# A change to a kernel

A Trainium2 kernel in Tile. Each change is traced through the code before it is run; then its result is given, and at the end why.

## The inputs

From the reference program:

~~~python
D_MODEL = 2048
BATCH = 1
SEQ = 256
DEPTH = 1
D_MIX = D_MODEL
D_SSD = D_MIX // 2
SSD_HEAD_DIM = 64
SSD_HEADS = D_SSD // SSD_HEAD_DIM
SSD_GROUPS = 2
SSD_HEADS_PER_GROUP = SSD_HEADS // SSD_GROUPS
SSD_STATE = 128
SSD_CONV = 5
SSD_CHUNK = 128
SSD_CONV_DIM = D_SSD + 2 * SSD_GROUPS * SSD_STATE
D_POOL = D_MIX - D_SSD
POOL_WINDOWS = (2, 4, 8, 16)
POOL_GROUPS = len(POOL_WINDOWS)
POOL_GROUP_DIM = D_POOL // POOL_GROUPS
D_IN_PROJ = D_SSD + SSD_CONV_DIM + 2 * SSD_HEADS + D_POOL
D_FF = 5632
FFN_CONV = 3
D_PLE = 256
EPS = 1e-6
F32 = jnp.float32
DEPTH_2 = 2
N_MIXERS = 2
N_FOX_LAYERS = (DEPTH_2 + 1) // 2
N_RET_LAYERS = DEPTH_2 // 2
FOX_HEAD_DIM = 128
FOX_HEADS = D_MODEL // FOX_HEAD_DIM
FOX_WIDTH = FOX_HEADS * FOX_HEAD_DIM
FOX_BLOCK = 128
FOX_IN_COLS = 4 * FOX_WIDTH + FOX_HEADS
RET_QK_DIM = 256
RET_HEADS = D_MODEL // RET_QK_DIM
RET_V_DIM = 2 * RET_QK_DIM
RET_QK_WIDTH = RET_HEADS * RET_QK_DIM
RET_V_WIDTH = RET_HEADS * RET_V_DIM
RET_CHUNK = 128
def setup_inputs(seed=0):
    out = dict(first_inputs(seed))
    for name, value in second_inputs(seed + 1).items():
        if name != "x":
            out[name + "_2"] = value
    return out
def setup_inputs(seed=0):
    import zlib
    import numpy as np
    out = dict(_drawn_inputs(seed))
    spreads = {}
    factors = {'mix_norm_pre': 2.675,
     'mix_norm_post': 3.727,
     'ssd_conv_b': 3.243,
     'ssd_norm': 5.015,
     'ffn_norm_pre': 3.505,
     'ffn_norm_post': 4.981,
     'ffn_conv_b': 5.13,
     'ple_norm_pre': 8.0,
     'ple_norm_post': 5.334,
     'fox_q_gain_2': 8.0,
     'fox_k_gain_2': 8.0,
     'ssd_d': 4.978}
    for name, (base, spread) in spreads.items():
        noise = np.random.default_rng([zlib.crc32(name.encode()), seed]).standard_normal(out[name].shape)
        drawn = base * np.exp(spread * noise) if base else spread * noise
        out[name] = __import__('jax').numpy.asarray(drawn.astype(out[name].dtype))
    for name, factor in factors.items():
        out[name] = (out[name] * factor).astype(out[name].dtype)
    return out
~~~

## The kernel

This version passes the check below. Parts that the changes do not touch are left out, as marked.

~~~python
from collections import deque
from contextlib import ExitStack
import numpy as np
import concourse.bass as bass
import concourse.tile as tile
from concourse import mybir
from concourse._compat import with_exitstack
F32 = mybir.dt.float32
F32R = mybir.dt.float32r
AF = mybir.ActivationFunctionType
ALU = mybir.AluOpType
AX = mybir.AxisListType
P = 128
S = 256
D = 2048
NSLOT = 25
NTEMP = 8
NTINY = 14
MAXPAIR = 7
SCHED = [
    ("D0", 0), ("B0", 4), ("A0", 8), ("X0", 8), ("S0", 10), ("S1", 11), ("T0", 11), ("Y0", 12), ("Y1", 12),
    ("S2", 13), ("X1", 13), ("S3", 14), ("Y2", 14), ("S4", 14), ("Y3", 15), ("T1", 15), ("S5", 16), ("S6", 17),
# ... lines 23 to 26 left out
OUT_ORDER = ((2, 0), (3, 0), (2, 1), (3, 1), (0, 0), (0, 1), (1, 0), (1, 1), (2, 2), (3, 2), (0, 2), (1, 2))
LIVE = [
# ... lines 29 to 41 left out
DFF = 5632
ALPHA = 4.0 ** 0.25
def constants():
# ... lines 45 to 69 left out
    decay = np.transpose(dec, (1, 0, 2)).reshape(P, 8 * S).astype(np.float32)
    return {"c_base": c0.astype(np.float32), "c_ssd": c1, "c_rope": rope, "c_decay": decay}
class Stream:
    def __init__(self, k, order):
        self.k, self.order = k, order
        self.raw, self.pair = {}, {}
        self.nload = self.nsplit = self.ndone = 0
        self.live = []
        for n, v in LIVE:
            self.live += [v] * n
        self.live += [LIVE[-1][1]] * (len(order) + 16 - len(self.live))
    def _load(self):
        i = self.nload
        key, parts, kt, n = self.order[i]
        r = self.k.slot([P, kt, n], F32, "raw")
        for dst, src in parts:
            self.k.nc.sync.dma_start(dst(r), src)
        self.raw[i] = r
        self.nload += 1
    def _split(self):
        i = self.nsplit
        if i not in self.raw:
            self._load()
        key, parts, kt, n = self.order[i]
        r = self.raw.pop(i)
        if kt == 16:
            w = self.k.slot([P, kt, 64], F32R, "few")
            if n < 32:
                self.k.nc.vector.tensor_scalar(w[:, :, n : 32], r, 0.0, None, op0=ALU.mult)
            self.k.nc.scalar.activation(w[:, :, :n], r, AF.Copy)
            self.k.nc.vector.tensor_sub(w[:, :, 32 : 32 + n], r, w[:, :, :n].bitcast(F32))
            self.pair[i] = (w, None)
            self.nsplit += 1
            return
        hi = self.k.slot([P, kt, n], F32R, "hi")
        lo = self.k.slot([P, kt, n], F32R, "lo")
        self.k.nc.scalar.activation(hi, r, AF.Copy)
        self.k.nc.vector.tensor_sub(lo, r, hi.bitcast(F32))
        self.pair[i] = (hi, lo)
        self.nsplit += 1
    def fits(self, pairs, raws):
        d = self.ndone
        for t in range(d, d + max(pairs, 1) + 1):
            if self.live[t] + 2 * max(d + pairs - t, 0) + raws + (0 if t < d + pairs else 2) > NSLOT:
                return False
        return True
    def split_fine(self):
        key, parts, kt, n = self.order[0]
        r = self.raw.pop(0)
        hi = self.k.slot([P, kt, n], F32R, "hi")
        lo = self.k.slot([P, kt, n], F32R, "lo")
        self.pair[0] = (hi, lo)
        self.nsplit += 1
        for q in range(kt):
            self.k.nc.scalar.activation(hi[:, q], r[:, q], AF.Copy)
            self.k.nc.vector.tensor_sub(lo[:, q], r[:, q], hi[:, q].bitcast(F32))
            yield
    def pump(self, most=99):
        n = len(self.order)
        while True:
            pairs, raws = self.nsplit - self.ndone, self.nload - self.nsplit
            if self.nload < n and raws < 3 and self.fits(pairs, raws + 1):
                self._load()
            elif most and self.nsplit < n and raws and pairs < MAXPAIR and self.fits(pairs + 1, raws):
                self._split()
                most -= 1
            elif self.nload < n and raws < 4 and self.fits(pairs, raws + 1):
                self._load()
            else:
                return
    def get(self, key, ahead=0, most=2):
        i = self.ndone + ahead
        assert self.order[i][0] == key, (self.order[i][0], key)
        while self.nsplit <= i:
            self._split()
        self.pump(most)
        return self.pair[i]
    def done(self):
        del self.pair[self.ndone]
        self.ndone += 1
class Kern:
    def __init__(self, ctx, tc, a, out):
        self.tc, self.nc, self.a, self.out = tc, tc.nc, a, out
        self.ctx = ctx
        self.pool = ctx.enter_context(tc.tile_pool(name="sb", bufs=1))
        self.psp = ctx.enter_context(tc.tile_pool(name="ps", bufs=8, space=bass.MemoryType.PSUM))
        self.n = 0
        self.fill = deque()
        self.left = 0
        self.later = []
    def nm(self, s):
        self.n += 1
        return f"{s}_{self.n}"
    def slot(self, shape, dt, name):
        return self.pool.tile(shape, dt, name=self.nm(name), tag="slot", bufs=NSLOT)
    def temp(self, shape, name="t", dt=F32):
        return self.pool.tile(shape, dt, name=self.nm(name), tag="temp", bufs=NTEMP)
    def tiny(self, shape, name="q"):
        return self.pool.tile(shape, F32, name=self.nm(name), tag="tiny", bufs=NTINY)
    def keep(self, shape, name, dt=F32):
        return self.pool.tile(shape, dt, name=name, tag=name)
    def ps(self, shape, name="ps"):
        return self.psp.tile(shape, F32, name=self.nm(name), tag="ps")
    def mm(self, o, l, r, start, stop):
        self.nc.tensor.matmul(o, l, r, start=start, stop=stop, skip_group_check=True)
    def tr(self, o, i):
        k = i.shape[0]
        self.nc.tensor.transpose(o, i, self.ident[:k, :k])
    def act(self, o, i, f, **kw):
        self.nc.scalar.activation(o, i, f, **kw)
    def stt(self, o, x, s, y, op0, op1):
        self.nc.vector.scalar_tensor_tensor(o, x, s, y, op0=op0, op1=op1)
    def rstd(self, o, ssum, scale, eps):
        self.act(o, ssum, AF.Sqrt, scale=scale, bias=eps)
        self.nc.vector.reciprocal(o, o)
    def softplus(self, v, n):
        nc = self.nc
        w, u, s, q, r = (self.tiny([P, n], "sp") for _ in range(5))
        self.stt(w, v, -1.0, v, ALU.mult, ALU.max)
        self.act(u, w, AF.Exp, scale=-1.0)
        nc.vector.tensor_scalar(w, u, 2.0, None, op0=ALU.add)
        nc.vector.reciprocal(w, w)
        nc.vector.tensor_mul(s, u, w)
        nc.vector.tensor_mul(q, s, s)
        nc.vector.tensor_scalar(w, q, 1.0 / 19.0, None, op0=ALU.mult)
        for d in (17, 15, 13, 11, 9, 7, 5, 3):
            self.stt(w, w, 1.0 / d, q, ALU.add, ALU.mult)
        self.stt(w, w, 1.0, s, ALU.add, ALU.mult)
        nc.vector.tensor_scalar(r, v, 0.0, None, op0=ALU.max)
        self.stt(r, w, 2.0, r, ALU.mult, ALU.add)
        return r
    def fillers(self, fs, pieces):
        self.fill.extend(fs)
        self.left = pieces
    def defer(self, ticks, f):
        self.later.append([ticks, f])
    def tick(self):
        now = [f for n, f in self.later if n <= 1]
        self.later = [[n - 1, f] for n, f in self.later if n > 1]
        for f in now:
            f()
        if self.fill:
            n = -(-len(self.fill) // max(self.left, 1))
            for _ in range(n):
                self.fill.popleft()()
            self.left -= 1
    def drain(self):
        while self.fill:
            self.fill.popleft()()
    def part_a(self, ps, toks, hi, lo, xs, n, first, last, mid=None):
        kt = len(xs)
        for t in toks:
            o = ps[t][:, :n]
            c = slice(t * P, (t + 1) * P)
            for q in range(kt):
                self.mm(o, xs[q][0][:, c], hi[:, q, :n], first and q == 0, False)
                self.mm(o, xs[q][0][:, c], lo[:, q, :n], False, False)
            if mid:
                mid()
            for q in range(kt):
                self.mm(o, xs[q][1][:, c], hi[:, q, :n], False, last and q == kt - 1)
    def unit_a(self, keys, x, evac, n=512, phased=0, between=None, mid=None):
        W = self.W
        ps = [self.ps([P, 512], "pa") for _ in range(2)]
        m = len(keys)
        np_ = m - phased
        for i in range(np_):
            hi, lo = W.get(keys[i], most=0 if between and not phased and i == 0 else 2)
            self.part_a(ps, (0,), hi, lo, x(i), n, i == 0, i == m - 1)
            if between and not phased and i == 0:
                between()
            self.part_a(ps, (1,), hi, lo, x(i), n, i == 0, i == m - 1)
            W.done()
            if i < m - 1:
                self.tick()
        if phased:
            for j in range(phased):
                i = np_ + j
                hi, lo = W.get(keys[i], ahead=j)
                self.part_a(ps, (0,), hi, lo, x(i), n, i == 0, i == m - 1)
                if j == 0:
                    self.tick()
            evac(0, ps[0])
            if between:
                between()
            for j in range(phased):
                i = np_ + j
                hi, lo = W.pair[W.ndone]
                self.part_a(ps, (1,), hi, lo, x(i), n, i == 0, i == m - 1, mid if j == phased - 1 else None)
                W.done()
                if j < phased - 1:
                    W.pump()
            evac(1, ps[1])
            W.pump(1)
        else:
            W.pump(1)
            evac(0, ps[0])
            self.tick()
            self.defer(1, lambda: evac(1, ps[1]))
            W.pump(1)
            return
        self.tick()
    def unit_b(self, keys, x, evac, nt=4):
        W = self.W
        ps = [self.ps([P, 2, S], "pb") for _ in range((nt + 1) // 2)]
        m = len(keys)
        for i in range(m):
            hi, lo = W.get(keys[i])
            xs = x(i)
            for q in range(len(xs)):
                xh, xl = xs[q]
                for j in range(nt):
                    o = ps[j // 2][:, j % 2]
                    c = slice(j * P, (j + 1) * P)
                    f = i == 0 and q == 0
                    e = i == m - 1 and q == len(xs) - 1
                    self.mm(o, hi[:, q, c], xh, f and j % 2 == 0, False)
                    self.mm(o, hi[:, q, c], xl, False, False)
                    self.mm(o, lo[:, q, c], xh, False, e)
            W.done()
            if i < m - 1:
                self.tick()
        W.pump(1)
        evac(0, ps[0])
        self.tick()
        self.defer(1, lambda: evac(1, ps[1]))
        W.pump(1)
    def rows_b(self, key, x, m):
        W = self.W
        p = self.ps([P, 512], "pr")
        w, _ = W.get(key)
        for q in range(16):
            xh, xl = x(q // 4)[q % 4]
            self.mm(p[: 32 + m, :S], w[:, q, : 32 + m], xh, q == 0, False)
            self.mm(p[: 32 + m, :S], w[:, q, : 32 + m], xl, False, q == 15)
        W.done()
        W.pump()
        t = self.temp([P, S], "rows")
        self.act(t[: 32 + m], p[: 32 + m, :S], AF.Copy)
        return t
    def new_t(self, name):
        return [None] * 4
    def xk(self, xt):
        return lambda i: [(xt[i][:, 0, q], xt[i][:, 1, q]) for q in range(4)]
    def to_t(self, src, xt, t, step=None):
        for i in range(4):
            if step and i:
                next(step)
            p = self.ps([P, 4, P], "tp")
            for q in range(4):
                self.tr(p[:, q], src[:, (4 * i + q) * P : (4 * i + q + 1) * P])
            if xt[i] is None:
                xt[i] = self.slot([P, 2, 4, S], F32R, "xt")
            o = xt[i][:, :, :, t * P : (t + 1) * P]
            self.act(o[:, 0], p, AF.Copy)
            self.nc.vector.tensor_sub(o[:, 1], p, o[:, 0].bitcast(F32))
    def row(self, ap):
        r = self.slot([P, D], F32, "row")
        self.nc.sync.dma_start(r, ap.to_broadcast([P, D]))
        return r
    def evac_rms(self, y, ssq, g, u, t, p):
        c = slice(u * 512, (u + 1) * 512)
        j = self.temp([P, 512], "junk")
        self.act(j, p, AF.Square, accum_out=ssq[:, t, u : u + 1])
        self.nc.vector.tensor_mul(y[t][:, c], p, g[:, c])
    def rms_add(self, h, y, ssq, t):
        r = self.tiny([P, 1], "r")
        self.nc.vector.tensor_reduce(r, ssq[:, t], axis=AX.X, op=ALU.add)
        self.rstd(r, r, 1.0 / D, self.eps6)
        s2 = self.tiny([P, 2], "s2")
        for q in range(2):
            c = slice(q * 1024, (q + 1) * 1024)
            self.stt(h[t][:, c], y[t][:, c], r, h[t][:, c], ALU.mult, ALU.add)
            self.act(y[t][:, c], h[t][:, c], AF.Square, accum_out=s2[:, q : q + 1])
        return s2
    def rms_apply(self, y, h, s2, g, t):
        r = self.tiny([P, 1], "r")
        self.nc.vector.tensor_reduce(r, s2, axis=AX.X, op=ALU.add)
        self.rstd(r, r, 1.0 / D, self.eps6)
        for q in range(2):
            c = slice(q * 1024, (q + 1) * 1024)
            self.stt(y[t][:, c], h[t][:, c], r, g[:, c], ALU.mult, ALU.mult)
    def evac_ln(self, h, bn, u, t, p):
        c = slice(u * 512, (u + 1) * 512)
        self.stt(h[t][:, c], h[t][:, c], ALPHA, p, ALU.mult, ALU.add)
        self.nc.vector.bn_stats(bn[:, t, u], h[t][:, c])
    def ln_apply(self, h, bn, g, b, t, done=None):
        mv = self.tiny([P, 2], "mv")
        self.nc.vector.bn_aggr(mv, bn[:, t])
        r = self.tiny([P, 1], "r")
        self.rstd(r, mv[:, 1:2], 1.0, self.eps5)
        n = 512 if done and t else 1024
        for q in range(0, D, n):
            c = slice(q, q + n)
            self.stt(h[t][:, c], h[t][:, c], mv[:, 0:1], g[:, c], ALU.subtract, ALU.mult)
            self.stt(h[t][:, c], h[t][:, c], r, b[:, c], ALU.mult, ALU.add)
            if done:
                done(t, c)
    def plan(self):
        a = self.a
        order = []
        def mat(name, w, r0, c0, n=512):
            src = w[r0 : r0 + 512, c0 : c0 + n].rearrange("(k p) n -> p k n", p=P)
            order.append(((name, r0, c0), [(lambda r: r, src)], 4, n))
        def full(name, w, c0, rows=range(0, 2048, 512)):
            for r0 in rows:
                mat(name, w, r0, c0)
        w = a["w_in"][0]
        full("w_in", w, 2592)
        full("w_in", w, 2048)
        order.append(("dt", [(lambda r: r, w[:, 2560:2592].rearrange("(k p) n -> p k n", p=P))], 16, 32))
        for c0 in (1024, 1536, 3104, 0):
            full("w_in", w, c0)
        order.append(("pool", [(lambda r: r, a["pool_w"][0].rearrange("g (k p) n -> p (g k) n", p=P))], 8, 256))
        full("w_in", w, 512)
        w = a["w_out"][0]
        for i, u in OUT_ORDER:
            full("w_out", w, 512 * u, (512 * i,))
        full("w_out", w, 1536)
        w = a["w_ffn_up"][0]
        for u in range(11):
            full("up", w, DFF + 512 * u)
            full("up", w, 512 * u)
        w = a["w_ffn_down"][0]
        for u in range(4):
            full("down", w, 512 * u, range(0, DFF, 512))
        for u in range(4):
            src = a["w_ple"][0][:, 512 * u : 512 * u + 512].rearrange("(k p) n -> p k n", p=P)
            order.append((("ple", u), [(lambda r: r, src)], 2, 512))
            full("gate", a["w_ple_gate"][0], 512 * u)
        w = a["fox_w_in_2"][0]
        full("fox", w, 4096)
        order.append(("f", [(lambda r: r, w[:, 8192:8208].rearrange("(k p) n -> p k n", p=P))], 16, 16))
        for g in range(4):
            if g:
                full("fox", w, 4096 + 512 * g)
            full("fox", w, 512 * g)
            full("fox", w, 2048 + 512 * g)
        for g in range(4):
            full("fox", w, 6144 + 512 * g)
        for u in range(4):
            full("fox_out", a["fox_w_out_2"][0], 512 * u)
        w = a["ret_w_in_2"][0]
        def qk(h):
            for r0 in range(0, 2048, 512):
                order.append(
                    (
                        ("qk", r0, h),
                        [
                            (lambda r: r[:, :, 0:256], w[r0 : r0 + 512, 256 * h : 256 * h + 256].rearrange("(k p) n -> p k n", p=P)),
                            (lambda r: r[:, :, 256:512], w[r0 : r0 + 512, 2048 + 256 * h : 2304 + 256 * h].rearrange("(k p) n -> p k n", p=P)),
                        ],
                        4,
                        512,
                    )
                )
        full("ret", w, 4096)
        qk(0)
        for h in range(1, 8):
            full("ret", w, 4096 + 512 * h)
            qk(h)
            full("ret", w, 8192 + 512 * (h - 1))
        full("ret", w, 8192 + 512 * 7)
        for u in range(4):
            full("ret_out", a["ret_w_out_2"][0], 512 * u, range(0, 4096, 512))
        return order
    def keys(self, name, c0, rows=range(0, 2048, 512)):
        return [(name, r0, c0) for r0 in rows]
    def setup(self):
        nc, a = self.nc, self.a
        base = self.keep([P, 272], "base")
        nc.sync.dma_start(base, a["c_base"])
        self.base = base
        self.ident, self.mask = base[:, 0:128], base[:, 128:256]
        self.sel = self.keep([P, 16], "sel", F32R)
        eps = self.keep([P, 2], "eps")
        nc.gpsimd.memset(eps[:, 0:1], 1e-6)
        nc.gpsimd.memset(eps[:, 1:2], 1e-5)
        self.eps6, self.eps5 = eps[:, 0:1], eps[:, 1:2]
        self.act(self.tiny([P, 1], "warm"), self.eps6, AF.Sqrt)
    def vectors(self):
        nc, a, base = self.nc, self.a, self.base
        self.dtb = self.keep([P, 32], "dtb")
        nc.sync.dma_start(self.dtb, a["ssd_dt_bias"].rearrange("o d h -> o (d h)").to_broadcast([P, 32]))
        self.alog = self.keep([P, 32], "alog")
        nc.sync.dma_start(self.alog, a["ssd_a_log"].rearrange("o d h -> o (d h)").to_broadcast([P, 32]))
        self.bf = self.keep([P, 16], "bf")
        nc.sync.dma_start(self.bf, a["fox_b_f_2"].to_broadcast([P, 16]))
        col = self.keep([P, 274], "col")
        self.cols = col
        r = [self.temp([P, P], "vec") for _ in range(4)]
        def vec(d, ap):
            nc.sync.dma_start(d, ap)
        vec(r[0][0:60], a["ssd_conv_w"][0].rearrange("j (i p) -> (j i) p", p=P))
        vec(r[0][60:72], a["ssd_conv_b"].rearrange("o (i p) -> (o i) p", p=P))
        vec(r[0][72:80], a["pool_scale"].rearrange("o (i p) -> (o i) p", p=P))
        vec(r[0][80:88], a["ssd_norm"].rearrange("o (i p) -> (o i) p", p=P))
        dd = self.tiny([P, 2], "dd")
        vec(dd[0:8], a["ssd_d"].rearrange("o (i e) -> (o i) e", e=2))
        vec(r[1][0:88], a["ffn_conv_w"][0, 0:2].rearrange("j (i p) -> (j i) p", p=P))
        vec(r[2][0:44], a["ffn_conv_w"][0, 2:3].rearrange("j (i p) -> (j i) p", p=P))
        vec(r[2][44:88], a["ffn_conv_b"].rearrange("o (i p) -> (o i) p", p=P))
        vec(r[2][88:89], a["fox_q_gain_2"])
        vec(r[2][89:90], a["fox_k_gain_2"])
        def place():
            self.act(self.sel, base[:, 256:272], AF.Copy)
            self.act(r[3][0:8].rearrange("i (e q) -> i e q", e=2), dd[0:8].unsqueeze(2).to_broadcast([8, 2, 64]), AF.Copy)
            p = self.ps([P, 512], "cols")
            self.tr(p[:, 0:88], r[0][:88])
            self.tr(p[:, 88:96], r[3][:8])
            self.tr(p[:, 96:184], r[1][:88])
            self.tr(p[:, 184:274], r[2][:90])
            self.act(col, p[:, :274], AF.Copy)
        self.place = place
        self.cw = lambda j, i: col[:, 12 * j + i : 12 * j + i + 1]
        self.cb = lambda i: col[:, 60 + i : 61 + i]
        self.pscale = lambda i: col[:, 72 + i : 73 + i]
        self.snorm = lambda i: col[:, 80 + i : 81 + i]
        self.dskip = lambda i: col[:, 88 + i : 89 + i]
        self.fw = lambda j, i: col[:, 96 + 44 * j + i : 97 + 44 * j + i]
        self.fb = lambda i: col[:, 228 + i : 229 + i]
        self.qg, self.kg = col[:, 272:273], col[:, 273:274]
    def run(self):
        nc, a = self.nc, self.a
        self.W = Stream(self, self.plan())
        h = [self.slot([P, D], F32, "h") for _ in range(2)]
        gr = self.slot([P, D], F32, "g1")
        nc.sync.dma_start(gr[0:1], a["mix_norm_pre"])
        for t in range(2):
            for q in range(2):
                c = slice(q * 1024, (q + 1) * 1024)
                nc.sync.dma_start(h[t][:, c], a["x"][0, t * P : (t + 1) * P, c])
            if t == 0:
                self.setup()
        one = self.temp([P, P], "one")
        nc.vector.memset(one[0:1], 1.0)
        self.W.pump(0)
        self.vectors()
        gp = [self.ps([P, 512], "g") for _ in range(4)]
        for q in range(4):
            self.mm(gp[q], one[0:1], gr[0:1, 512 * q : 512 * q + 512], True, True)
        xt = self.new_t("xt")
        y = [self.slot([P, D], F32, "y") for _ in range(2)]
        def chain(t):
            s2 = self.tiny([P, 2], "s2")
            for q in range(2):
                c = slice(q * 1024, (q + 1) * 1024)
                self.act(y[t][:, c], h[t][:, c], AF.Square, accum_out=s2[:, q : q + 1])
            r = self.tiny([P, 1], "r")
            nc.vector.tensor_reduce(r, s2, axis=AX.X, op=ALU.add)
            self.rstd(r, r, 1.0 / D, self.eps6)
            for q in range(4):
                c = slice(q * 512, (q + 1) * 512)
                self.stt(y[t][:, c], h[t][:, c], r, gp[q], ALU.mult, ALU.mult)
# ... lines 524 to 533 left out
    def conv5(self, dst, p, i0):
        for j in range(2):
            self.act(dst[:, j], p[:, j], AF.Identity, scale=self.cw(2, i0 + j), bias=self.cb(i0 + j))
        for j in range(2):
            i = i0 + j
            o, s = dst[:, j], p[:, j]
            for k in (0, 1, 3, 4):
                d = k - 2
                lo, hi = max(0, -d), S - max(0, d)
                self.stt(o[:, lo:hi], s[:, lo + d : hi + d], self.cw(k, i), o[:, lo:hi], ALU.mult, ALU.add)
        self.act(dst, dst, AF.Silu)
    def mixer(self, xt, second):
# ... lines 546 to 549 left out
        TL, TG, SG, SL = (cst[:, 128 * i : 128 * i + 128] for i in range(4))
        ones = cst[:, 512:640]
        mx = [None, None]
        def f_u(b, p, u):
# ... lines 554 to 571 left out
            ic = cst[:, 640 + 256 * g : 896 + 256 * g]
            nc.vector.tensor_mul(v, v, ic.unsqueeze(1).to_broadcast([P, 2, S]))
            nc.vector.tensor_sub(v, v, up[:, :, 8:264])
            hi, lo = mx[u][:, 0, 2 * b : 2 * b + 2], mx[u][:, 1, 2 * b : 2 * b + 2]
# ... lines 576 to 578 left out
        def ev_u(t, p):
            ut[t] = self.temp([P, 512], "ut")
            self.act(ut[t], p, AF.Copy)
        def f_ut():
            for b in range(2):
                p = self.ps([P, 2, S], "uT")
                for j in range(2):
                    for t in range(2):
                        self.tr(p[:, j, t * P : (t + 1) * P], ut[t][:, (2 * b + j) * P : (2 * b + j + 1) * P])
                f_u(b, p, 0)
        self.unit_a(self.keys("w_in", 2592), x, ev_u, between=second)
        self.defer(1, self.place)
        self.defer(2, f_ut)
        sm = self.slot([P, 2048], F32, "sm")
        bc = sm[:, 0:1024].rearrange("p (i t) -> p i t", i=4)
# ... lines 594 to 603 left out
        def f_dt():
# ... lines 605 to 608 left out
            v3, p3 = v.rearrange("p (c h) -> p c h", c=2), p[:, 0:128].rearrange("p (c h) -> p c h", c=2)
            nc.vector.tensor_add(v3, p3[:, :, 0:32], self.dtb.unsqueeze(1).to_broadcast([P, 2, 32]))
            nc.vector.tensor_add(v3, p3[:, :, 32:64], v3)
            dt = self.softplus(v, 64)
# ... lines 613 to 615 left out
            self.stt(da.rearrange("p (c h) -> p c h", c=2), dt.rearrange("p (c h) -> p c h", c=2), -1.0,
                     ea.unsqueeze(1).to_broadcast([P, 2, 32]), ALU.mult, ALU.mult)
            st["dt"], st["da"] = dt, da
            nc.vector.tensor_scalar(rr, cst[:, 0:512], 0.0, None, op0=ALU.mult)
            self.act(selp.rearrange("p i (e q) -> p i e q", e=2),
                     self.sel.bitcast(F32).rearrange("p (i e) -> p i e", e=2).unsqueeze(3).to_broadcast([P, 8, 2, 64]), AF.Copy)
        def f_cb():
            p = self.ps([P, 4, P], "cb")
            for g in range(2):
                for c in range(2):
                    self.mm(p[:, 2 * g + c], bc[:, g, c * P : (c + 1) * P], bc[:, 2 + g, c * P : (c + 1) * P], g == 0 and c == 0, True)
            for g in range(2):
                for c in range(2):
                    nc.vector.tensor_mul(cbm[g].rearrange("p (c d l) -> p c d l", c=2, d=2)[:, c],
                                         p[:, 2 * g + c].unsqueeze(1).to_broadcast([P, 2, P]),
                                         cst[:, 0:256].rearrange("p (d l) -> p d l", d=2))
        def f_btok():
            p = self.ps([P, 4, P], "bt")
            for g in range(2):
                for d in range(2):
                    self.tr(p[:, 2 * g + d], bc[:, g, d * P : (d + 1) * P])
            self.act(btok, p.rearrange("p a b -> p (a b)"), AF.Copy)
# ... lines 638 to 661 left out
        def f_xdt(g):
# ... lines 663 to 665 left out
            for c in range(2):
                p = self.ps([P, 4, P], "xt")
                for i in range(4):
                    self.tr(p[:, i], xs[:, 4 * g + i, c * P : (c + 1) * P])
                for d in range(2):
                    s = dt[:, 32 * c + 16 * d + 8 * g : 32 * c + 16 * d + 8 * g + 8]
                    nc.vector.tensor_mul(xd[:, 2 * c + d].rearrange("p (h q) -> p h q", h=8),
                                         p.rearrange("p a (e q) -> p (a e) q", e=2),
                                         s.unsqueeze(2).to_broadcast([P, 8, 64]))
            dx = [self.temp([P, 512], "dx") for _ in range(2)]
            for d, k in ((0, 0), (1, 3)):
                s = dte[:, 16 * d + 8 * g : 16 * d + 8 * g + 8]
                nc.vector.tensor_mul(dx[d].rearrange("p (h q) -> p h q", h=8),
                                     xd[:, k].rearrange("p (h q) -> p h q", h=8),
                                     s.unsqueeze(2).to_broadcast([P, 8, 64]))
            st["dx"] = dx
        def f_state(g):
            for d, o in ((0, stf), (1, stb)):
                p = self.ps([P, 512], "st")
                self.mm(p, btok[:, 256 * g + 128 * d : 256 * g + 128 * d + 128], st["dx"][d], True, True)
                self.act(o, p, AF.Copy)
        def f_seg(i):
            ac = st["ac"]
            m = []
            for h in (2 * i, 2 * i + 1):
                p = self.ps([P, 512], "seg")
                self.mm(p, self.sel[:112, h : h + 1].to_broadcast([112, P]), rr[:112], True, True)
                e = self.temp([P, 512], "e")
                for c in range(2):
                    for d in range(2):
# ... lines 696 to 702 left out
            self.mm(p[:, :S], selp[:112, i], rr[:112, 128:384], True, True)
            eo = self.temp([P, S], "eo")
            self.act(eo, p[:, :S], AF.Exp)
            st["m", i], st["eo", i] = m, eo
        def f_y(i):
# ... lines 708 to 711 left out
            for e in range(2):
                o = p[64 * e : 64 * e + 64]
                for c in range(2):
                    for d in range(2):
                        self.mm(o[:, c * P : (c + 1) * P], xd[:, 2 * c + d, 128 * j + 64 * e : 128 * j + 64 * e + 64],
                                m[e][:, (2 * c + d) * P : (2 * c + d + 1) * P], c == 0 and d == 0, d == 1)
            self.mm(p[:, 256:384], stb[:, 128 * j : 128 * j + 128], bc[:, 2 + g, 0:128], False, True)
            self.mm(p[:, 384:512], stf[:, 128 * j : 128 * j + 128], bc[:, 2 + g, 128:256], False, True)
            nc.vector.tensor_mul(eo, p[:, 256:512], eo)
            nc.vector.tensor_add(eo, p[:, 0:256], eo)
            v = xs[:, i]
            self.stt(v, v, self.dskip(i), eo, ALU.mult, ALU.add)
        def f_gate(i):
            v = xs[:, i]
            nc.vector.tensor_mul(v, v, zt[i // 4][:, i % 4])
            sq = self.temp([P, S], "sq")
            self.act(sq, v, AF.Square)
            st["sq", i] = sq
        def f_ssq(i):
            g, j = i // 4, i % 4
            if j == 0:
                st["ssq", g] = self.ps([P, 512], "ssq")
            self.mm(st["ssq", g][:, :S], ones, st.pop(("sq", i)), j == 0, j == 3)
        def f_norm(g):
            rs = self.temp([P, S], "rs")
            self.rstd(rs, st["ssq", g][:, :S], 1.0 / 512.0, self.eps6)
            nc.vector.tensor_mul(xs[:, 4 * g : 4 * g + 4], xs[:, 4 * g : 4 * g + 4], rs.unsqueeze(1).to_broadcast([P, 4, S]))
            yt[g] = self.slot([P, 2, 4, S], F32R, "yt")
            for j in range(4):
                i = 4 * g + j
                hi, lo = yt[g][:, 0, j], yt[g][:, 1, j]
                self.act(hi, xs[:, i], AF.Copy, scale=self.snorm(i))
                self.stt(lo, xs[:, i], self.snorm(i), hi.bitcast(F32), ALU.mult, ALU.subtract)
        zt = [None, None]
        def f_z(b, p, u):
            if b == 0:
                zt[u] = self.slot([P, 4, S], F32, "zt")
            self.act(zt[u][:, 2 * b : 2 * b + 2], p, AF.Silu)
        def f_pool(g):
            whi, wlo = st["pool"]
            p = self.ps([P, 2, S], "pool")
            for o in range(2):
                for k in range(2):
                    xh, xl = mx[g // 2][:, 0, 2 * (g % 2) + k], mx[g // 2][:, 1, 2 * (g % 2) + k]
                    c = slice(o * P, (o + 1) * P)
                    self.mm(p[:, o], whi[:, 2 * g + k, c], xh, o == 0 and k == 0, False)
                    self.mm(p[:, o], whi[:, 2 * g + k, c], xl, False, False)
                    self.mm(p[:, o], wlo[:, 2 * g + k, c], xh, False, k == 1)
            if g % 2 == 0:
                yt[2 + g // 2] = self.slot([P, 2, 4, S], F32R, "yt")
# ... lines 762 to 766 left out
        steps = {"D": lambda i: f_dt(), "B": lambda i: (f_cb(), f_btok()), "A": lambda i: f_acum(), "X": f_xdt, "S": f_seg,
                 "T": f_state, "Y": f_y, "G": f_gate, "Q": f_ssq, "N": f_norm}
        def ticks(a, n):
            return [lambda t=t: [steps[k[0]](int(k[1:])) for k, v in SCHED if v == t] for t in range(a, a + n)]
        xs = self.slot([P, 8, S], F32, "xs")
        def unit_x(u):
            self.unit_b(self.keys("w_in", 1024 + 512 * u), x,
                        lambda b, p: self.conv5(xs[:, 4 * u + 2 * b : 4 * u + 2 * b + 2], p, 4 * u + 2 * b))
        self.fillers(ticks(0, 4), 4)
        unit_x(0)
# ... lines 777 to 791 left out
        ps = {}
# ... lines 793 to 814 left out
        def end(t, p):
            self.evac_rms(y, ssq, g, 3, t, p)
            s2 = self.rms_add(h, y, ssq, t)
            self.rms_apply(y, h, s2, g2, t)
        self.xt = xt = self.new_t("xt")
        self.unit_a(self.keys("w_out", 1536), yk, end, phased=4, mid=lambda: self.to_t(y[0], xt, 0))
        self.y = y
    def ffn(self):
        nc, a, W = self.nc, self.a, self.W
        h, y, xt = self.h, self.y, self.xt
        x = self.xk(xt)
        hs = []
        for u in range(11):
            val = [None, None]
            if u == 0:
                vt = [None, None]
                def ev(t, p):
                    vt[t] = self.temp([P, 512], "vt")
                    self.act(vt[t], p, AF.Copy)
                def vtr():
                    for b in range(2):
                        val[b] = self.ps([P, 2, S], "val")
                    for t in range(2):
                        for j in range(4):
                            self.tr(val[j // 2][:, j % 2, t * P : (t + 1) * P], vt[t][:, j * P : (j + 1) * P])
                self.unit_a(self.keys("up", DFF), x, ev, phased=4, between=lambda: self.to_t(y[1], xt, 1))
                del y
                self.y = None
                self.defer(1, vtr)
            else:
                def ev(b, p, val=val):
                    val[b] = p
# ... lines 847 to 849 left out
            def eg(b, p, u=u, hu=hu, val=val):
                t = self.temp([P, 2, S], "g")
                for j in range(2):
                    i = 4 * u + 2 * b + j
# ... lines 854 to 865 left out
        self.xt = None
# ... lines 867 to 874 left out
        def end(t, p):
            self.evac_rms(y, ssq, g, 3, t, p)
            s2 = self.rms_add(h, y, ssq, t)
            self.rms_apply(y, h, s2, g2, t)
        pt = self.temp([P, 2, S], "p")
        nc.sync.dma_start(pt, a["p"][0, 0].rearrange("(t p) c -> p t c", p=P))
        self.pp = pp = self.slot([P, 2, 2, S], F32R, "pT")
        def f_p():
            p = self.ps([P, 2, S], "pT")
            for k in range(2):
                for t in range(2):
                    self.tr(p[:, k, t * P : (t + 1) * P], pt[:, t, k * P : (k + 1) * P])
            self.act(pp[:, 0], p, AF.Copy)
            nc.vector.tensor_sub(pp[:, 1], p, pp[:, 0].bitcast(F32))
        self.defer(2, f_p)
        self.xt = xt = self.new_t("xt")
        self.unit_a(self.keys("down", 1536, rows), hk, end, phased=4, mid=lambda: self.to_t(y[0], xt, 0))
        self.y = y
    def ple(self):
        nc, a, W = self.nc, self.a, self.W
        h, y = self.h, self.y
        xt, pp = self.xt, self.pp
# ... lines 897 to 901 left out
        self.xt = xt2 = self.new_t("xt")
        def first():
            self.to_t(y[1], xt, 1)
        for u in range(4):
# ... lines 906 to 909 left out
            def ev(t, p, u=u, pl=pl):
                if not gp:
                    gp.append(self.row(a["ple_norm_post"]))
                c = slice(u * 512, (u + 1) * 512)
                s = self.temp([P, 512], "sig")
                self.act(s, p, AF.Sigmoid)
                nc.vector.tensor_mul(yn[t][:, c], s, pl[t])
# ... lines 917 to 929 left out
    def fox(self):
        nc, a, W = self.nc, self.a, self.W
        h = self.h
        xt = self.xt
        x = self.xk(xt)
        vo, qt, kt, yt = {}, {}, {}, {}
        cr = self.slot([P, 512], F32R, "crow")
        tri = self.temp([P, 256], "tri")
        nc.sync.dma_start(tri[:, 0:128], a["c_ssd"][:, 0:128])
        nc.sync.dma_start(tri[:, 128:256], a["c_ssd"][:, 512:640])
        fr = {}
        def ev_v(g):
            def ev(t, p):
                if t == 0:
                    vo[g] = self.slot([P, 2, 2, 512], F32, "vo")
                self.act(vo[g][:, 0, t], p, AF.Copy)
            return ev
        def ev_qk(d, g, gain, scale):
            st = {}
            def ev(t, p):
                if t == 0:
                    d[g] = self.slot([P, 2, 4, S], F32R, "qk")
                sq = self.tiny([P, 4], "sq")
                j = self.temp([P, 512], "junk")
                for e in range(4):
                    c = slice(e * P, (e + 1) * P)
# ... lines 956 to 959 left out
                nc.vector.tensor_mul(j.rearrange("p (e q) -> p e q", e=4), p.rearrange("p (e q) -> p e q", e=4),
                                     sq.unsqueeze(2).to_broadcast([P, 4, P]))
                st[t] = j
                if t == 1:
                    self.defer(3, tp)
            def tp():
                for t in range(2):
                    pt = self.ps([P, 4, P], "qT")
                    for e in range(4):
                        self.tr(pt[:, e], st[t][:, e * P : (e + 1) * P])
                    hi, lo = d[g][:, 0, :, t * P : (t + 1) * P], d[g][:, 1, :, t * P : (t + 1) * P]
                    self.act(hi, pt, AF.Copy, scale=gain)
                    self.stt(lo, pt, gain, hi.bitcast(F32), ALU.mult, ALU.subtract)
                st.clear()
            return ev
        def f_lf():
            p = self.ps([P, 512], "fT")
            for t in range(2):
                self.tr(p[:, 48 * t : 48 * t + 48], fr["f"][:48, t * P : (t + 1) * P])
            v = self.tiny([P, 32], "v")
            v3, p3 = v.rearrange("p (c h) -> p c h", c=2), p[:, 0:96].rearrange("p (c h) -> p c h", c=2)
            nc.vector.tensor_add(v3, p3[:, :, 0:16], self.bf.unsqueeze(1).to_broadcast([P, 2, 16]))
            self.stt(v3, p3[:, :, 32:48], -1.0, v3, ALU.mult, ALU.subtract)
            lf = self.softplus(v, 32)
            nc.vector.tensor_scalar(lf, lf, -1.0, None, op0=ALU.mult)
            fr["lf"] = lf
# ... lines 986 to 1002 left out
        def f_s(n):
# ... lines 1004 to 1007 left out
            for t in range(2):
# ... lines 1009 to 1012 left out
                self.mm(o, q[:, 1, e, qs], k[:, 0, e], False, False)
                self.mm(o, so.to_broadcast([48, P]), cr[:48, 256:512], False, True)
            w = self.temp([P, 2, S], "w")
            mx = self.tiny([P, 2], "mx")
            nc.vector.tensor_tensor_reduce(w[:, 0, 0:P], p[:, 0, 0:P], self.mask, op0=ALU.add, op1=ALU.max, scale=1.0,
# ... lines 1018 to 1031 left out
        def f_pt(n):
            w = fr.pop(("w", n))
            p = self.ps([P, 512], "pT")
            self.tr(p[:, 0:128], w[:, 0, 0:P])
            self.tr(p[:, 128:256], w[:, 1, 0:P])
            self.tr(p[:, 256:384], w[:, 1, P:S])
            t = self.temp([P, 384], "pt")
            self.act(t, p[:, 0:384], AF.Copy)
            fr["pt", n] = t
        def f_o(n):
            g, e = n // 4, n % 4
            t = fr.pop(("pt", n))
            c = slice(e * P, (e + 1) * P)
            p = self.ps([P, 512], "o")
            self.mm(p[:, 0:256], vo[g][:, 0, 0, c], t[:, 0:256], True, False)
            self.mm(p[:, 128:256], vo[g][:, 0, 1, c], t[:, 256:384], False, True)
            self.act(vo[g][:, 1, e // 2, (e % 2) * S : (e % 2 + 1) * S], p[:, 0:256], AF.Copy)
        def att(g):
            ns = range(4 * g, 4 * g + 4)
            fs = []
            for n in ns:
                fs.append(lambda n=n: f_s(n))
                if n > ns[0]:
                    fs.append(lambda n=n: f_pt(n - 1))
                if n > ns[0] + 1:
                    fs.append(lambda n=n: f_o(n - 2))
            fs += [lambda: f_pt(ns[3]), lambda: f_o(ns[2]), lambda: f_o(ns[3])]
            return fs
        for g in range(4):
            self.unit_a(self.keys("fox", 4096 + 512 * g), x, ev_v(g), phased=0 if g else 4,
                        between=None if g else lambda: self.to_t(h[1], xt, 1))
            if g == 0:
                fr["f"] = self.rows_b("f", x, 16)
                self.defer(2, f_lf)
                self.defer(4, f_c)
            else:
                self.drain()
# ... lines 1069 to 1071 left out
        def ev_g(g):
            def ev(b, p):
                if b == 0:
                    yt[g] = self.slot([P, 2, 4, S], F32R, "yt")
                t = self.temp([P, 2, S], "sg")
                self.act(t, p, AF.Silu)
                nc.vector.tensor_mul(t, t, vo[g][:, 1, b].rearrange("p (e q) -> p e q", e=2))
                hi, lo = yt[g][:, 0, 2 * b : 2 * b + 2], yt[g][:, 1, 2 * b : 2 * b + 2]
                self.act(hi, t, AF.Copy)
                nc.vector.tensor_sub(lo, t, hi.bitcast(F32))
            return ev
        self.left = 3
        for g in range(4):
# ... lines 1085 to 1090 left out
        self.xt = xt2 = self.new_t("xt")
# ... lines 1092 to 1095 left out
            def ev(t, p, u=u):
                self.evac_ln(h, bn, u, t, p)
                if u == 3:
                    self.ln_apply(h, bn, gr, br, t)
            self.unit_a(self.keys("fox_out", 512 * u), yk, ev, phased=4 if u == 3 else 0,
                        mid=(lambda: self.to_t(h[0], xt2, 0)) if u == 3 else None)
    def ret(self):
        nc, a, W = self.nc, self.a, self.W
        h = self.h
        xt = self.xt
# ... lines 1106 to 1113 left out
        def ev_v(n):
            def ev(t, p):
                if t == 0:
                    vo[n] = self.slot([P, 2, 2, 512], F32R, "v")
                self.act(vo[n][:, 0, t], p, AF.Copy)
                nc.vector.tensor_sub(vo[n][:, 1, t], p, vo[n][:, 0, t].bitcast(F32))
            return ev
        def ev_qk(n):
            def ev(b, p):
                if b == 0:
                    qk[n] = self.slot([P, 2, 4, S], F32R, "qk")
                A = self.temp([P, 2, S], "ra")
                B = self.temp([P, 2, S], "rb")
                nc.vector.tensor_mul(A, p, cs)
                nc.vector.tensor_mul(B, p, sn)
                nc.vector.tensor_sub(A[:, 0], A[:, 0], B[:, 1])
                nc.vector.tensor_add(A[:, 1], A[:, 1], B[:, 0])
                hi, lo = qk[n][:, 0, 2 * b : 2 * b + 2], qk[n][:, 1, 2 * b : 2 * b + 2]
                self.act(hi, A, AF.Copy)
                nc.vector.tensor_sub(lo, A, hi.bitcast(F32))
            return ev
        def f_s(n):
            w = qk.pop(n)
            p = self.ps([P, 2, S], "s")
            for t in range(2):
                ks = slice(t * P, (t + 1) * P)
                for j in range(2):
                    o = p[:, t]
                    self.mm(o, w[:, 0, 2 + j, ks], w[:, 0, j], t == 0 and j == 0, False)
                    self.mm(o, w[:, 0, 2 + j, ks], w[:, 1, j], False, False)
                    self.mm(o, w[:, 1, 2 + j, ks], w[:, 0, j], False, j == 1)
            s = self.temp([P, 384], "s")
            nc.vector.tensor_mul(s[:, 0:256], p[:, 0], dec[:, n])
            nc.vector.tensor_mul(s[:, 256:384], p[:, 1, P:S], dec[:, n, 0:P])
            sh, sl = self.temp([P, 384], "sh", F32R), self.temp([P, 384], "sl", F32R)
            self.act(sh, s, AF.Copy)
            nc.vector.tensor_sub(sl, s, sh.bitcast(F32))
# ... lines 1151 to 1169 left out
        def ev_g(n):
            st = {}
            def ev(t, p):
                j = self.temp([P, 512], "sg")
                self.act(j, p, AF.Silu)
                nc.vector.tensor_mul(j, j, fr["o", n][:, t])
                st[t] = j
                if t == 1:
                    del fr["o", n]
                    self.defer(2, tp)
            def tp():
                yt[n] = self.slot([P, 2, 4, S], F32R, "yt")
                for t in range(2):
                    pt = self.ps([P, 4, P], "yT")
                    for e in range(4):
                        self.tr(pt[:, e], st[t][:, e * P : (e + 1) * P])
                    hi, lo = yt[n][:, 0, :, t * P : (t + 1) * P], yt[n][:, 1, :, t * P : (t + 1) * P]
                    self.act(hi, pt, AF.Copy)
                    nc.vector.tensor_sub(lo, pt, hi.bitcast(F32))
                st.clear()
            return ev
        for n in range(8):
            self.unit_a(self.keys("ret", 4096 + 512 * n), x, ev_v(n), phased=0 if n else 4,
                        between=None if n else lambda: self.to_t(h[1], xt, 1))
            self.unit_b([("qk", r0, n) for r0 in range(0, 2048, 512)], x, ev_qk(n))
            self.defer(2, lambda n=n: f_s(n))
            self.defer(4, lambda n=n: f_o(n))
            if n:
                self.unit_a(self.keys("ret", 8192 + 512 * (n - 1)), x, ev_g(n - 1))
# ... lines 1199 to 1202 left out
        def store(t, c):
            nc.sync.dma_start(self.out[0, t * P : (t + 1) * P, c], h[t][:, c])
        rows = range(0, 4096, 512)
        for u in range(4):
            def ev(t, p, u=u):
                self.evac_ln(h, bn, u, t, p)
                if u == 3:
                    self.ln_apply(h, bn, gr, br, t, store)
            self.unit_a(self.keys("ret_out", 512 * u, rows), yk, ev, phased=4 if u == 3 else 0)
@with_exitstack
def build(ctx: ExitStack, tc: tile.TileContext, aps, out):
    ctx.enter_context(tc.manual_schedule())
    Kern(ctx, tc, aps, out).run()
_INS = [
# ... lines 1217 to 1222 left out
def kernel(**inputs):
# ... lines 1224 to 1228 left out
    aps = {
        n: nc.dram_tensor(f"in_{n}", v.shape, mybir.dt.from_np(v.dtype), kind="ExternalInput").ap()
        for n, v in arrays.items()
    }
    out = nc.dram_tensor("out_0_dram", (1, S, D), F32, kind="ExternalOutput").ap()
    with tile.TileContext(nc) as tc:
        build(tc, aps, out)
    r = _run(nc, [{f"in_{n}": v for n, v in arrays.items()}], core_ids=[0])
    return r.results[0]["out_0_dram"]
~~~

## The check

Each version is built for the chip and then run in the instruction-level simulator with its race detector on. The run must end, and the outputs must be finite and agree with the reference within bounds. A version can fail by a data race, a semaphore race, a deadlock, NaN or inf, wrong values, a read of memory that it has not written, or a refusal by the build. The simulator fills memory that was never written with NaN and refuses most reads of bytes that still belong to an earlier tile. Tile gives a tile its slot at its first write; tiles of one tag take their slots in the order in which the code first writes them, while other ready work may be reordered; a deadlock over slots is found when the kernel is built.

## Change 1, to the kernel above

~~~diff
--- before.py
+++ after.py
@@ -277,15 +277,14 @@
             hi, lo = W.get(keys[i])
             xs = x(i)
             for q in range(len(xs)):
-                xh, xl = xs[q]
+                xh, both = xs[q][0], xs[q][2]
                 for j in range(nt):
                     o = ps[j // 2][:, j % 2]
                     c = slice(j * P, (j + 1) * P)
                     f = i == 0 and q == 0
                     e = i == m - 1 and q == len(xs) - 1
-                    self.mm(o, hi[:, q, c], xh, f and j % 2 == 0, False)
-                    self.mm(o, hi[:, q, c], xl, False, False)
-                    self.mm(o, lo[:, q, c], xh, False, e)
+                    self.mm(o, lo[:, q, c], xh, f and j % 2 == 0, False)
+                    self.mm(o.unsqueeze(1).to_broadcast([P, 2, S]), hi[:, q, c], both, False, e)
             W.done()
             if i < m - 1:
                 self.tick()
@@ -299,7 +298,7 @@
         p = self.ps([P, 512], "pr")
         w, _ = W.get(key)
         for q in range(16):
-            xh, xl = x(q // 4)[q % 4]
+            xh, xl = x(q // 4)[q % 4][:2]
             self.mm(p[: 32 + m, :S], w[:, q, : 32 + m], xh, q == 0, False)
             self.mm(p[: 32 + m, :S], w[:, q, : 32 + m], xl, False, q == 15)
         W.done()
@@ -310,7 +309,7 @@
     def new_t(self, name):
         return [None] * 4
     def xk(self, xt):
-        return lambda i: [(xt[i][:, 0, q], xt[i][:, 1, q]) for q in range(4)]
+        return lambda i: [(xt[i][:, 0, q], xt[i][:, 1, q], xt[i][:, :, q]) for q in range(4)]
     def to_t(self, src, xt, t, step=None):
         for i in range(4):
             if step and i:
~~~

### Trace

1. Hunk by hunk.
- `unit_b`: takes `xs[q][0]` and a new `xs[q][2]`. Three matmuls per (q, j) become two: lo by xh carries `start`, then hi by `both` goes into `o.unsqueeze(1).to_broadcast([P, 2, S])` and carries `stop`. It touches the two "pb" PSUM tiles.
- `rows_b`: slices the tuple with `[:2]`.
- `xk`: adds the view `xt[i][:, :, q]`. No tile, tag, semaphore or DMA is added.

2. Shape of the new view. `xt[i]` is `self.slot([P, 2, 4, S], F32R, "xt")`. `[:, :, q]` is [128, 2, 256], with the outer step 4*256 = 1024 elements and the inner run contiguous. For q=3 the last element is 1024 + 3*256 + 255 = 2047, the last of the 2048 in the slot's row. It stays in bounds. Dim 0 is the partition dim, and the two later dims step within the partition.

3. Size and operand legality. Moving columns are 2*256 = 512, the stated maximum. The stationary `hi[:, q, c]` is [128, 128] F32R and `both` is F32R, the same pair of dtypes as before. The output names 512 positions over 256 fp32 addresses, 1 KiB inside one 2 KiB bank, so the one-bank limit in the Trainium skill's PSUM page holds. Output shape [P, 2, S] equals the moving shape.

4. Who writes the bytes of `both`? `to_t` writes `o[:, 0]` with `self.act` and `o[:, 1]` with `tensor_sub`, for each token half t. In `fox`, the t=1 half is written through `between=` of the first `unit_a`, before any later `unit_b`. The same half-tiles were read as xh and xl before, so the merged read covers exactly their union. `ret` has the same order: `unit_a` first, then the `unit_b` on ("qk", ...). Tile orders the reads after both writers.

5. PSUM bits, first trip: i=0, q=0. j=0: lo by xh with start=True clears the bits of the whole bank of `ps[0]`, then overwrites columns 0..255 and sets their bits. The broadcast matmul then has start=False and finds every bit of these columns set. j=1: start=False, while columns 256..511 have clear bits, so lo by xh overwrites and sets them; the broadcast matmul adds. j=2 and j=3 repeat this in `ps[1]`. No later start clears an open group.

6. Does one matmul that names each address twice lose an addition? With a start flag on it, the second half would overwrite the first; the start flag is on the lo product instead. With flag 0 and bits set, the PSUM page states that each output element is accumulated into its destination. TensorE streams column by column: column n meets address n with `hi·xh`, and column 256+n meets the same address with `hi·xl`, 256 columns later. By the per-element rule the sum is lo·xh + hi·xh + hi·xl, the former three products. The skill's warning on repeated destinations is about DMA; it does not say how one matmul treats them. An evaluator that gathers, adds and scatters once would lose hi·xh, and that would be grossly wrong. This stays an open risk, not a demonstrated fault.

7. Middle and last trips. i=1, q=2: `f` is False, so both matmuls add. i=3, q=3: `e` is True, and the stop flag lands on the broadcast matmul, the last into each o. Per (i, q, j), two instructions replace three on the same in-order engine, and `skip_group_check=True` remains. `evac(0, ps[0])` follows all of them, so it reads finished sums.

8. Other users of the tuple. `part_a` indexes `xs[q][0]` and `xs[q][1]`, and a third member does not disturb it. `rows_b` would have failed to unpack three values; `[:2]` closes that. Printed `unit_b` calls take `x` from `xk`, so index 2 exists. `ple`, part of `mixer` and the later `fox` calls are partly left out, and any unpacking there is not visible.

9. Slots and deadlock. `self.W.get` and `W.done()` are unchanged in place and number, and no allocation or first write moves. `xt` lifetimes end at the same trips. Reordering the products changes only fp32 rounding.

10. Weighing. Bounds, bits, bank and ordering close. The riskiest access is the zero-step output of the hi matmul. It is covered by the preceding `self.mm(o, lo[:, q, c], xh, f and j % 2 == 0, False)`, which sets all its bits, together with element-wise accumulation. The forecast is a pass; wrong values from a lost first half is the main alternative, and a build refusal of the repeated output comes after it.

Verdict before the run: it passes the check (chance of passing: 62 in 100).

### Result

The version was refused by the build.

~~~text
AssertionError: Matmult output 0 (pb_71_371): the access pattern [[512, 128], [0, 2], [1, 256]] ([step, count] pairs, steps in elements) names some elements more than once. No semaphore wait can go between two writes of one instruction, and bass does not define which of them stays (an accumulating DMA loses additions). Name each element once, or split the instruction into several, each waiting for the one before to complete.
  line 528, in run: self.mixer(xt, lambda: self.to_t(y[1], xt, 1))
  line 594, in mixer: self.unit_b(self.keys("w_in", 2048), x, lambda b, p: self.conv5(bc[:, 2 * b : 2 * b + 2], p, 8 + 2 * b))
  line 287, in unit_b: self.mm(o.unsqueeze(1).to_broadcast([P, 2, S]), hi[:, q, c], both, False, e)
  line 174, in mm: self.nc.tensor.matmul(o, l, r, start=start, stop=stop, skip_group_check=True)
~~~

## Why change 1 failed

Another version passed the same check. Against the failing version:

~~~diff
--- before.py
+++ after.py
@@ -271,34 +271,40 @@
         self.tick()
     def unit_b(self, keys, x, evac, nt=4):
         W = self.W
-        ps = [self.ps([P, 2, S], "pb") for _ in range((nt + 1) // 2)]
+        ps = [self.ps([P, 2, S], "pb") for _ in range(nt)]
         m = len(keys)
         for i in range(m):
             hi, lo = W.get(keys[i])
             xs = x(i)
             for q in range(len(xs)):
-                xh, both = xs[q][0], xs[q][2]
+                xh, _, both = xs[q]
                 for j in range(nt):
-                    o = ps[j // 2][:, j % 2]
                     c = slice(j * P, (j + 1) * P)
                     f = i == 0 and q == 0
                     e = i == m - 1 and q == len(xs) - 1
-                    self.mm(o, lo[:, q, c], xh, f and j % 2 == 0, False)
-                    self.mm(o.unsqueeze(1).to_broadcast([P, 2, S]), hi[:, q, c], both, False, e)
+                    self.mm(ps[j][:, 0], lo[:, q, c], xh, f, False)
+                    self.mm(ps[j], hi[:, q, c], both, False, e)
             W.done()
             if i < m - 1:
                 self.tick()
         W.pump(1)
-        evac(0, ps[0])
+        def out(b):
+            t = self.temp([P, 2, S], "pbs")
+            for j in range(2):
+                o = ps[2 * b + j]
+                self.act(t[:, j], o[:, 1], AF.Copy)
+                self.nc.vector.tensor_add(t[:, j], o[:, 0], t[:, j])
+            evac(b, t)
+        out(0)
         self.tick()
-        self.defer(1, lambda: evac(1, ps[1]))
+        self.defer(1, lambda: out(1))
         W.pump(1)
     def rows_b(self, key, x, m):
         W = self.W
         p = self.ps([P, 512], "pr")
         w, _ = W.get(key)
         for q in range(16):
-            xh, xl = x(q // 4)[q % 4][:2]
+            xh, xl, _ = x(q // 4)[q % 4]
             self.mm(p[: 32 + m, :S], w[:, q, : 32 + m], xh, q == 0, False)
             self.mm(p[: 32 + m, :S], w[:, q, : 32 + m], xl, False, q == 15)
         W.done()
~~~

The message states the rule: bass refuses an instruction whose output access pattern names an element more than once. The line that breaks it is `self.mm(o.unsqueeze(1).to_broadcast([P, 2, S]), hi[:, q, c], both, False, e)`.

`o` is 256 fp32 columns of a "pb" tile. `unsqueeze(1).to_broadcast` adds a dim of step 0 and count 2, which gives the printed pattern `[[512, 128], [0, 2], [1, 256]]`. That is 2*256 = 512 positions per partition on 256 addresses. The products `hi·xh` and `hi·xl` were both meant to add into the same column. The build stops at the first `unit_b` call it reaches in `mixer`, on "Matmult output 0".

The repair gives each j its own tile, `ps = [self.ps([P, 2, S], "pb") for _ in range(nt)]`, and writes `self.mm(ps[j], hi[:, q, c], both, False, e)`. This names 512 distinct columns, exactly one bank. Columns 0 to 255 collect lo·xh + hi·xh. Columns 256 to 511 have bits cleared by the start matmul, so their first write overwrites and later ones add hi·xl. `out` then copies `o[:, 1]` to SBUF and adds `o[:, 0]`, so each instruction has one PSUM input. The repair cures the fault: no output repeats an element, and the three products are still all summed.

On a chip. The build refuses this version, so no program exists and nothing reaches a chip.

The trace in hindsight. Step 3 went wrong. It noticed that "The output names 512 positions over 256 fp32 addresses", yet closed legality on bank size, matching shape and the 512-column maximum. That an output may repeat an address was assumed.

Step 6 raised the right question. It answered from the per-element accumulation rule, which describes separate matmuls and says nothing of repeats inside one. It set the DMA warning on repeated destinations aside, and weighed only the arithmetic. The zero step of `to_broadcast` on the output was printed in the diff. The printed passing code uses `to_broadcast` on inputs only, never on an output, which marked this operand as new. Step 10 put a build refusal last of three and forecast a pass.

Step 4 started from `fox` and `ret`, whereas the first `unit_b` is in `mixer`. There `second`, passed as `between=second`, fills the t=1 half, so its conclusion on ordering stands. The counts in steps 2 and 5 hold.

To carry over. When a change puts `to_broadcast` or any step-0 dim on an instruction's output, count its positions against its distinct addresses. If they differ, bass refuses the matmul, even where accumulation into the repeated column is the intent.
